# A change to a kernel

A Trainium2 kernel in raw Bass. Each change is traced through the code before it is run; then its result is given, and at the end why.

## The inputs

From the reference program:

~~~python
D_MODEL = 1024
BATCH = 1
SEQ = 512
DEPTH = 2
GRID_W = 64
CTX_LEN = 256
N_MIXERS = 2
N_ATTN_LAYERS = (DEPTH + 1) // 2
N_GLA_LAYERS = DEPTH // 2
ALPHA = (2.0 * DEPTH) ** 0.25
BETA = (8.0 * DEPTH) ** -0.25
LN_EPS = 1e-5
DIFF_HEADS = 8
DIFF_HEAD_DIM = D_MODEL // DIFF_HEADS // 2
Q_BLOCK = 128
ROPE_BASE = 10000.0
ROT_FREQS = DIFF_HEAD_DIM // 4
GLA_HEADS = 4
GLA_DK = D_MODEL // 2 // GLA_HEADS
GLA_DV = D_MODEL // GLA_HEADS
GLA_GATE_RANK = 16
GLA_TAU = 16.0
GLA_CHUNK = 64
N_EXPERTS = 16
N_GROUPS = 4
EXPERTS_PER_GROUP = N_EXPERTS // N_GROUPS
TOP_K = 2
D_EXPERT = D_MODEL // 2
MOE_BLOCK = 128
kernel_name = 'hybrid_diffattn_gla_grouped_moe_prefix'
_drawn_inputs = setup_inputs
def setup_inputs(seed: int = 0) -> dict:
    key = jax.random.key(seed)
    ks = jax.random.split(key, 24)
    def nrm(k, shape, scale):
        return jax.random.normal(k, shape, jnp.float32) * scale
    dk_tot = GLA_HEADS * GLA_DK
    dv_tot = GLA_HEADS * GLA_DV
    return {
        'x': nrm(ks[0], (BATCH, SEQ, D_MODEL), 1.0),
        'c': nrm(ks[1], (BATCH, D_MODEL), 1.0),
        'ctx': nrm(ks[2], (BATCH, CTX_LEN, D_MODEL), 1.0),
        'c_ctx': nrm(ks[3], (D_MODEL,), 1.0),
        'ada_w': nrm(ks[4], (DEPTH, D_MODEL, 6 * D_MODEL), D_MODEL ** -0.5),
        'ada_b': nrm(ks[5], (DEPTH, 6 * D_MODEL), 0.02),
        'ln_g': 1.0 + nrm(ks[6], (DEPTH, 2, D_MODEL), 0.02),
        'ln_b': nrm(ks[7], (DEPTH, 2, D_MODEL), 0.02),
        'attn_w_qkv': nrm(ks[8], (N_ATTN_LAYERS, D_MODEL, 3 * D_MODEL), D_MODEL ** -0.5),
        'attn_w_o': nrm(ks[9], (N_ATTN_LAYERS, D_MODEL, D_MODEL), BETA * D_MODEL ** -0.5),
        'attn_lambda': nrm(ks[10], (N_ATTN_LAYERS, 4, DIFF_HEAD_DIM), 0.1),
        'attn_subln_g': 1.0 + nrm(ks[11], (N_ATTN_LAYERS, 2 * DIFF_HEAD_DIM), 0.02),
        'gla_w_in': nrm(ks[12], (N_GLA_LAYERS, D_MODEL, 2 * dk_tot + 2 * dv_tot), D_MODEL ** -0.5),
        'gla_wg_down': nrm(ks[13], (N_GLA_LAYERS, 2, D_MODEL, GLA_GATE_RANK), D_MODEL ** -0.5),
        'gla_wg_up': nrm(ks[14], (N_GLA_LAYERS, 2, GLA_GATE_RANK, dk_tot), GLA_GATE_RANK ** -0.5),
        'gla_bg': nrm(ks[15], (N_GLA_LAYERS, 2, dk_tot), 0.1),
        'gla_norm_g': 1.0 + nrm(ks[16], (N_GLA_LAYERS, GLA_DV), 0.02),
        'gla_w_o': nrm(ks[17], (N_GLA_LAYERS, dv_tot, D_MODEL), BETA * dv_tot ** -0.5),
        'router_w': nrm(ks[18], (D_MODEL, N_EXPERTS), D_MODEL ** -0.5),
        'router_b': nrm(ks[19], (N_EXPERTS,), 0.01),
        'moe_w_gate': nrm(ks[20], (DEPTH, N_EXPERTS, D_MODEL, D_EXPERT), D_MODEL ** -0.5),
        'moe_w_up': nrm(ks[21], (DEPTH, N_EXPERTS, D_MODEL, D_EXPERT), D_MODEL ** -0.5),
        'moe_w_down': nrm(ks[22], (DEPTH, N_EXPERTS, D_EXPERT, D_MODEL), BETA * D_EXPERT ** -0.5),
    }
def setup_inputs(seed=0):
    import zlib
    import numpy as np
    out = dict(_drawn_inputs(seed))
    spreads = {}
    factors = {'attn_subln_g': 4.037, 'gla_bg': 2.956, 'gla_norm_g': 5.367}
    for name, (base, spread) in spreads.items():
        noise = np.random.default_rng([zlib.crc32(name.encode()), seed]).standard_normal(out[name].shape)
        drawn = base * np.exp(spread * noise) if base else spread * noise
        out[name] = jnp.asarray(drawn.astype(out[name].dtype))
    for name, factor in factors.items():
        out[name] = (out[name] * factor).astype(out[name].dtype)
    return out
~~~

## The kernel

This version passes the check below. Parts that the changes do not touch are left out, as marked.

~~~python
from contextlib import ExitStack
import math
import numpy as np
import concourse.bass as bass
from concourse import mybir
ALU = mybir.AluOpType
ACT = mybir.ActivationFunctionType
F32 = mybir.dt.float32
I32 = mybir.dt.int32
AX = mybir.AxisListType
P = 128
D = 1024
KC = D // P
SEQ, CTX = 512, 256
TOK = SEQ + CTX
LT, CT = SEQ // P, CTX // P
NT = LT + CT
ALPHA = 4.0 ** 0.25
EPS = 1e-5
HEADS, HD = 8, 64
# ... lines 21 to 29 left out
TILES = [NT, LT]
HB = P // 2
NTHR = TOK // HB
POS = NE // 2
RANK_AT = [0, 2, 5, 6, 9, 10, 13, 14, 1, 15, 12, 11, 8, 7, 4, 3]
MAXP = [31, 23]
PADB = MAXP[0] + 3
ROWC = 128
STREAM = [("ada", 0, j) for j in range(4)]
# ... lines 39 to 45 left out
GLA0 = len(STREAM)
# ... lines 47 to 76 left out
LAYER0_COUNTS = {
# ... lines 78 to 89 left out
    "y_all": 1,
    "scat": 192,
# ... lines 92 to 104 stand in the diff
    "lgk": 64,
    "ya_ld0": 64,
# ... lines 107 to 109 left out
def after(l, name, v):
    return v + (LAYER0_COUNTS[name] if l else 0)
def constants():
    ident = np.eye(P, dtype=np.float32)
# ... lines 114 to 129 left out
    cs = np.stack([np.cos(ang), np.sin(ang)], 1).astype(np.float32).reshape(P, 2 * SEQ)
# ... lines 131 to 135 left out
    row = np.zeros((P, ROWC), np.float32)
# ... lines 137 to 144 left out
def build(nc, a, out, consts, dumps=None):
    dumps = dumps or {}
    stack = ExitStack()
    with stack:
        def sb(name, cols, dt=F32, parts=P):
            return stack.enter_context(nc.sbuf_tensor(name, [parts, cols], dt))
        def sem(name):
            return stack.enter_context(nc.semaphore(name))
        def dram(name, shape, dt=F32):
            return nc.dram_tensor(name, shape, dt, kind="Internal").ap()
        ring = sb("ring", RING * SLOT)
        A0, A1, A2, A3 = (sb(f"arena{i}", NT * D) for i in range(4))
# ... lines 157 to 163 stand in the diff
        rowc = cst[:, 4 * P:4 * P + ROWC]
        thr, key0, rank_at, half0, jrow = (rowc[:, 0:NTHR], rowc[:, 12:28], rowc[:, 28:44], rowc[:, 44:60],
                                           rowc[:, 60:60 + MAXP[0]])
        modd = dram("mod_rows", [2, 2, 6 * D])
        pad = dram("expert_rows", [PADB * P, D])
        xsave = dram("x_between_layers", [SEQ, D])
        cur = [0]
        def take(n):
            cur[0] += n
            return sm[:, cur[0] - n:cur[0]]
        c_raw, c_act = take(16), take(16)
        modc = [take(32) for _ in range(2)]
# ... lines 176 to 179 left out
        bst, mv, sd, nmu = take(12), take(2), take(2), take(2)
        W2 = take(12)
# ... lines 182 to 187 stand in the diff
        tabI = idx32[:, 12:135]
        peI, ldI, finI = tabI[:, 0:62], tabI[:, 62:118], tabI[:, 118:123]
# ... lines 190 to 199 left out
        modc_ld = sem("mod_cols_loaded")
        xt_mm = sem("x_transposed")
        ht_l = sem("h_latent_ready")
        ht_c = sem("h_context_ready")
        S = {}
        for n in ("proj_mm", "qraw", "rot_mm", "rope_cos", "rope_done", "ctx_ev", "v_mm", "v_ev",
                  "sc_mm", "sc_half", "maxed", "exped", "pmix", "at_mm", "at_ev_lo", "at_ev_hi", "o_mm", "o_ev",
                  "lam_ld", "lam_a", "lam_b", "rms_sqrt", "dve", "act", "pool",
                  "cs_ld", "xres_ld", "routerw_ld",
# ... lines 209 to 222 stand in the diff
        X = [A2[:, :].rearrange("p (t n) -> p t n", t=NT), A1[:, :].rearrange("p (t n) -> p t n", t=NT)]
        qT = A2[:, 0:4 * TOK].rearrange("p (h t) -> p h t", h=4)
        kT = A2[:, 4 * TOK:8 * TOK].rearrange("p (h t) -> p h t", h=4)
        vA = A3[:, 0:NT * 512].rearrange("p (t n) -> p t n", t=NT)
        PR = [A3[:, NT * 512 + i * 2 * TOK:NT * 512 + (i + 1) * 2 * TOK].rearrange("p (m k) -> p m k", m=2) for i in range(2)]
# ... lines 228 to 233 left out
        ADAT = [[A3[:, 1024:1536]], [half1[:, 0, :], half1[:, 1, :]], [A0[:, 4096 + i * 512:4608 + i * 512] for i in range(3)]]
        ADAB = [[A3[:, 1536:2048]], [half1[:, 2, :], half1[:, 3, :]], [A0[:, 2048 + i * 512:2560 + i * 512] for i in range(3)]]
# ... lines 236 to 242 stand in the diff
        RT = A0[:, 2048:4096]
        xrow = A0[:, 0:D]
        xT = A0[:, D:2 * D].rearrange("p (c t) -> p c t", c=KC)
        gsil, gate = A0[:, 2 * D:2 * D + FE], A0[:, 2 * D + FE:3 * D]
        gT = A0[:, 3 * D:3 * D + FE].rearrange("p (c t) -> p c t", c=4)
        ysb = A0[:, 4 * D:5 * D]
# ... lines 249 to 255 stand in the diff
        R1 = A2[:, 0:LT * D].rearrange("p (t n) -> p t n", t=LT)
        QK = A3[:, 0:4096].rearrange("p (h k t) -> p h k t", h=GH, k=2)
        KX = A3[:, 4096:5120].rearrange("p (h t) -> p h t", h=GH)
# ... lines 259 to 262 left out
        LS = W0[:, 1536:3072].rearrange("p (d t) -> p d t", d=2)
# ... lines 264 to 266 left out
        VARO = A0[:, 1536:2048].rearrange("p (k t) -> p k t", k=4)
        VARD = [A0[:, 2048 + 768 * i:2816 + 768 * i].rearrange("p (k t) -> p k t", k=6) for i in range(2)]
        KXG = A0[:, 3584:4096].rearrange("p (d t) -> p d t", d=2)
# ... lines 270 to 275 left out
        def bcast_row(ap_1d, n):
            return ap_1d.unsqueeze(0).to_broadcast([P, n])
# ... lines 278 to 297 left out
        def expert_stream(eng, l, stream, passed):
            with eng.Fori(1, POS) as m:
                o = 28 * stream - 4
                e = eng.value_load(ldI[0:1, bass.ds(4 * m + o, 1)], min_val=2, max_val=NE - 1)
                for i, done in enumerate(("u_mm", "g_mm", "yd_mm")):
                    r = eng.value_load(ldI[0:1, bass.ds(4 * m + o + 1 + i, 1)], min_val=1, max_val=2 * MAXP[l])
                    eng.wait_ge(L[l][done], r)
                    eng.sem_inc(passed, 1)
                    expert_load(eng, l, i, e, stream)
# ... lines 307 to 325 left out
        def _(sp):
# ... lines 327 to 339 left out
            def store_rows(ph):
                sp.wait_ge(ada_row, (4, 12, 24)[ph])
                for i, tile in enumerate(ADAT[ph]):
                    for q in range(4):
                        l, js, ps = rows_of(ph, i, q)
                        dst = modd[l].rearrange("s (j q n) -> q s j n", q=4, n=P)[q, :, js, :]
                        sp.dma_start(dst, tile[ps, :].rearrange("p (j n) -> p j n", j=4)).then_inc(ada_st[ph], 16)
            def free(p):
                q = before(p)
                kind, l, j = STREAM[q]
                if kind == "moe":
# ... lines 351 to 357 stand in the diff
                    sp.wait_ge(L[1]["rows2_ld"], after(1, "rows2_ld", 48))
                elif kind == "wo":
                    last = turns(l).index(("o", TILES[l] - 1))
                    sp.wait_ge(L[l]["turn_use"], after(l, "turn_use", last + 1))
                else:
                    sp.wait_ge(ring_used, used_value(q))
            def issue(p):
                if p >= RING:
                    free(p)
# ... lines 367 to 372 stand in the diff
                src = a["x"][0][t * P:(t + 1) * P, :] if t < LT else a["ctx"][0][(t - LT) * P:(t - LT + 1) * P, :]
                sp.dma_start(xst[:, t, :], src).then_inc(x_ld, 16)
# ... lines 375 to 394 left out
            for i in (0, 1, 2):
                free(MOE0 + i)
                expert_load(sp, 0, i, 0, 0)
            store_rows(2)
# ... lines 399 to 418 stand in the diff
        def _(pe):
# ... lines 420 to 422 left out
            def ada(n, dst):
# ... lines 424 to 426 left out
                for c in range(KC):
                    for q in range(4):
# ... lines 429 to 445 stand in the diff
            pe.wait_ge(silu_c, 1)
            for n in range(4):
                if n >= 2:
# ... lines 449 to 455 stand in the diff
            for hg in range(2):
                base = 4 + 3 * hg
                if hg:
                    pe.wait_ge(S["o_ev"], NT * 4 * hg)
# ... lines 460 to 617 left out
            def moe(l):
# ... lines 619 to 630 left out
                pe.sem_inc(E["yd_mm"], 1)
# ... lines 632 to 636 left out
                with pe.Fori(0, MAXP[l]) as j:
                    with pe.If(j + 1 < nb):
# ... lines 639 to 674 left out
                        mm.then_inc(E["yd_mm"], 1)
            pe.wait_ge(S["o_ev"], 48)
            pe.wait_ge(ada_row, 24)
# ... lines 678 to 687 stand in the diff
                if h == 0:
# ... lines 689 to 691 left out
                    pe.wait_ge(S["gq_ev"], i - 1)
# ... lines 693 to 699 stand in the diff
                        mm = pe.matmul(bank[2 + i % 2][:, 0:CTX], w[:, c, h * P:(h + 1) * P], hT[:, c, SEQ:TOK],
                                       start=(c == 0), stop=(c == KC - 1))
                    mm.then_inc(S["gk_mm"], 1)
                if h == 3:
                    pe.wait_ge(S["gq_mm"], i + 1)
# ... lines 705 to 712 stand in the diff
            for c in range(KC):
                mm = pe.matmul(bank[1][0:64, 0:CTX], wdn[:, c, :], hT[:, c, SEQ:TOK], start=(c == 0), stop=(c == KC - 1))
# ... lines 715 to 826 left out
            for t in range(LT):
                outputs(GH - 1, t)
# ... lines 829 to 834 stand in the diff
            def link(ins):
                cnt[0] += 1
                ins.then_inc(S["act"], 1)
                act.wait_ge(S["act"], cnt[0])
# ... lines 839 to 848 stand in the diff
            act.activation(lam4[:, 2:4], lam4[:, 0:2], ACT.Exp).then_inc(S["lam_b"], 1)
            context_h(0)
            for hg in range(2):
                if hg:
                    act.wait_ge(S["o_mm"], NT * 4 * hg)
                    act.wait_ge(ada_st[1], 128)
                for i in range(8 * hg, 8 * hg + 8):
                    hb, dst = i % 4, (qT, kT)[(i % 8) // 4]
# ... lines 857 to 866 left out
                scale = float(HD) ** -0.5
# ... lines 868 to 946 left out
            def moe(l):
                E = L[l]
                act.wait_ge(E["tbl"], 1)
                nb = act.value_load(finI[0:1, 2:3], min_val=9, max_val=MAXP[l] + 1)
                def turned(j):
# ... lines 952 to 959 stand in the diff
                turned(0)
                act.dma_start(xrow, pad[P:2 * P, :]).then_inc(E["gath"], 16)
                with act.Fori(0, MAXP[l]) as j:
                    with act.If(j + 1 < nb):
                        for h in range(2):
                            act.wait_ge(E["g_mm"], 2 * j + h + 1)
                            act.activation(gsil[:, h * 256:(h + 1) * 256], gbank[h], ACT.Silu).then_inc(E["silu"], 1)
                        turned(j + 1)
# ... lines 968 to 1006 stand in the diff
            act.wait_ge(S["gd_mm"], 1)
            act.activation(gdT[0:64, 0:SEQ], bank[0][0:64, :], ACT.Copy)
            act.activation(gdT[0:64, SEQ:TOK], bank[1][0:64, 0:CTX], ACT.Copy).then_inc(S["gd_ev"], 1)
# ... lines 1010 to 1016 stand in the diff
                act.activation(dst, bank[6 + n % 2][:, :], ACT.Copy if j < 4 else ACT.Silu).then_inc(S["gv_ev"], 1)
# ... lines 1018 to 1033 left out
            bias = lambda n: bstot[:, n:n + 1]
# ... lines 1035 to 1118 left out
        def _(v):
            cnt = [0]
            def link(ins):
                cnt[0] += 1
                ins.then_inc(S["dve"], 1)
                v.wait_ge(S["dve"], cnt[0])
            def ada(n, src):
# ... lines 1126 to 1128 left out
                cols = slice((m % 4) * P, (m % 4 + 1) * P)
                if m == 0:
                    v.wait_ge(adab_ld[ph], 64 * len(ADAB[ph]))
# ... lines 1132 to 1141 stand in the diff
            v.memset(ADAB[0][0], 0.0).then_inc(S["init"], 1)
            for n in range(4):
# ... lines 1144 to 1148 left out
            for i in range(2):
                ins = v.tensor_tensor_reduce(out=Z[:, i * HD:(i + 1) * HD], in0=lv4[:, 2 * i, :], in1=lv4[:, 2 * i + 1, :], scale=1.0, scalar=0.0,
# ... lines 1151 to 1157 left out
            for hg in range(2):
                for i in range(8 * hg, 8 * hg + 8):
                    hb, dst = i % 4, (qT, kT)[(i % 8) // 4]
# ... lines 1161 to 1224 left out
            def rms_rows(l):
# ... lines 1226 to 1232 left out
                for t in range(n):
# ... lines 1234 to 1236 left out
                    g = normg[l].unsqueeze(1).to_broadcast([P, nh, w])
                    if t == 0:
# ... lines 1239 to 1246 stand in the diff
                link(v.reciprocal(sd[:, col:col + 1], sd[:, col:col + 1]))
                v.scalar_tensor_tensor(nmu[:, col:col + 1], mv[:, 0:1], -1.0, sd[:, col:col + 1], ALU.mult, ALU.mult
                                       ).then_inc(L[l][name_r], 1)
            def mixer_norm(l):
                for t in range(TILES[l]):
# ... lines 1252 to 1254 left out
                    v.wait_ge(L[l]["rows2_ld"], after(l, "rows2_ld", 48 if t < LT else 64))
                    for h in range(2):
                        ins = v.tensor_tensor(Z[:, h * 512:(h + 1) * 512], bank[4 * (t % 2) + h][:, :], gm[:, h * 512:(h + 1) * 512], ALU.mult)
                    ins.then_inc(L[l]["z_done"], 1)
# ... lines 1259 to 1265 stand in the diff
                m = n * 16
                Mv, PM, aff = RT[:, 0:m], RT[:, 96:112 + m], RT[:, 208:208 + m]
# ... lines 1268 to 1310 left out
            def route_2(l):
# ... lines 1312 to 1370 left out
                for s in range(2):
                    ins = v.tensor_reduce(pet[:, :, s], bj[:, s], AX.X, ALU.add)
# ... lines 1373 to 1380 left out
            def moe(l):
# ... lines 1382 to 1384 left out
                def turned(j):
                    v.wait_ge(E["xt"], j + 1)
# ... lines 1387 to 1392 stand in the diff
                        for h in range(2):
                            v.wait_ge(E["silu"], 2 * j + h + 1)
                            cols = slice(h * 256, (h + 1) * 256)
                            v.tensor_tensor(gate[:, cols], bank[3][:, cols], gsil[:, cols], ALU.mult).then_inc(E["gmul"], 1)
                        for h in range(2):
                            v.wait_ge(E["gt_mm"], 2 * j + h + 1)
                            v.tensor_copy(gT[:, 2 * h:2 * h + 2, :], gtbank[h].rearrange("p (c t) -> p c t", c=2)).then_inc(E["gt_ev"], 1)
# ... lines 1400 to 1425 stand in the diff
                v.wait_ge(S["ls_exp"], h + 1)
                bg = bgc[:, 4 * d + h:4 * d + h + 1]
# ... lines 1428 to 1430 left out
                for o, w in [(b * P, P) for b in range(4)] + [(SEQ, CTX)]:
                    src, dst = LS[:, d, o:o + w], gb[:, d, o:o + w]
                    if d:
                        src, dst = src[:, ::-1], dst[:, ::-1]
                    one = ones[:, 0:1].to_broadcast([P, w])
                    ins = v.tensor_tensor_scan(dst, one, src, 0.0, ALU.mult, ALU.add)
# ... lines 1437 to 1520 left out
            mixer_norm(1)
# ... lines 1522 to 1527 stand in the diff
            def link(ins):
                cnt[0] += 1
                ins.then_inc(S["pool"], 1)
                g.wait_ge(S["pool"], cnt[0])
# ... lines 1532 to 1534 left out
            for i in range(16):
                hb, dst = i % 4, (qT, kT)[(i % 8) // 4]
# ... lines 1537 to 1539 left out
                g.tensor_tensor(dst[:, hb, 0:SEQ], qraw[i % 2], cosT, ALU.mult).then_inc(S["rope_cos"], 1)
                if i % 8 == 7:
                    l = i // 8
# ... lines 1543 to 1549 stand in the diff
                w = (P, DV)[l]
                gsrc = (a["attn_subln_g"][0], a["gla_norm_g"][0])[l]
                g.dma_start(normg[l], gsrc.unsqueeze(0).to_broadcast([P, w])).then_inc(L[l]["rows_ld"], 16)
                g.dma_start(rwt, a["router_w"].rearrange("(p c) e -> p c e", c=KC)).then_inc(S["routerw_ld"], 16)
            def mixer_rows(l):
# ... lines 1555 to 1592 left out
                g.wait_ge(E["turn_use"], after(l, "turn_use", turns(l).index(("o", TILES[l] - 1)) + 1))
                for i in (1, 2):
                    expert_load(g, l, i, 1, 1)
            def dispatch(l):
# ... lines 1597 to 1604 stand in the diff
            def gate_weights():
                link(g.memset(wdn, 0.0))
                g.sem_inc(S["wz"], 1)
                for d in range(2):
# ... lines 1609 to 1656 stand in the diff
            dispatch(0)
# ... lines 1658 to 1705 left out
~~~

## The check

Each version is built for the chip and then run in the instruction-level simulator with its race detector on. The run must end, and the outputs must be finite and agree with the reference within bounds. A version can fail by a data race, a semaphore race, a deadlock, NaN or inf, wrong values, a read of memory that it has not written, or a refusal by the build. The simulator fills memory that was never written with NaN and refuses most reads of bytes that still belong to an earlier tile. The race detector takes semaphore waits and drains, with what follows from them, as order. Queue order serves between TensorE's matmuls and transposes, except in the row-tile case below; on another engine it does not order a compute instruction's write after an earlier compute instruction's read, whatever the distance. It also counts as data races, when nothing orders them, two engines on one PSUM bank and 32-partition quadrant, reads included; two matmuls from different row tiles of one tiling mode into one bank and quadrant; and two Pool instructions in which different Q7 cores both read or both write the same 16 partitions, the cores being counted from each operand's start partition. A wait on an engine's compute instruction covers its earlier compute instructions. Most reads of SBUF or PSUM bytes last written under another tensor's name are refused, padding included.

## Change 1, to the kernel above

~~~diff
--- before.py
+++ after.py
@@ -92,13 +92,14 @@
     "mask": 1,
     "rank_mm": 1,
     "dest": 1,
-    "xfin": 6,
+    "xfin": 4,
+    "diag": 1,
+    "pd_mm": 6,
     "z2_done": 6,
     "bn2": 6,
     "ln2_sqrt": 6,
     "ln2_r": 6,
     "ln2_n": 6,
-    "ya_scaled": 6,
     "rows_ld": 16,
     "rows2_ld": 64,
     "rows3_ld": 64,
@@ -157,7 +158,7 @@
         cst = sb("cst", 4 * P + ROWC)
         cs = sb("cos_sin_or_masks", 8 * P)
         U = sb("union_small", 1792)
-        sm = sb("small", 372)
+        sm = sb("small", 388)
         idx32 = sb("idx32", 140, I32)
         bank = [stack.enter_context(nc.psum_tensor(f"bank{i}", [P, 512], F32)) for i in range(8)]
         ident, rot, tri, ones = (cst[:, i * P:(i + 1) * P] for i in range(4))
@@ -182,6 +183,7 @@
         bgc = take(8)
         epst = take(1)
         rb = take(16)
+        lnc = take(16)
         bstot, etot = take(24), take(12)
         ctot = [8, 22]
         destI = idx32[:, 0:12]
@@ -209,14 +211,14 @@
                   "gq_mm", "gq_ev", "gk_mm", "gk_ev", "gv_mm", "gv_ev", "gd_mm", "gd_ev",
                   "gw_ld", "gu_mm", "ls_exp", "ls_done", "lv_arg", "lv_exp", "lv_mul", "lv_mm", "lv_ev",
                   "tl_exp", "tl_done", "kc_exp", "kc_done", "kc_mm", "kc_ev", "st_mm", "st_ev", "off_mm", "off_ev", "go_mm", "go_ev",
-                  "gss", "wz", "router_b_ld", "passed", "bg_ld", "xsave_st", "mask_ld", "init", "outst", "sp_passed"):
+                  "gss", "wz", "router_b_ld", "passed", "xsave_st", "mask_ld", "lnc_ld", "t2_mm", "h2", "init", "outst", "yfill"):
             S[n] = sem(n)
         L = [{n: sem(n) for n in LAYER0_COUNTS}]
         L.append(dict(L[0]))
         for l in range(2):
             L[l].update({n: sem(f"{n}{l}") for n in (
                 "tbl", "gath",
-                "xt", "xt_a", "xt_v", "g_mm", "u_mm", "silu", "gmul", "gt_mm", "gt_ev", "yd_mm", "y_a", "y_v", "y_st", "yfill")})
+                "xt", "xt_a", "xt_v", "g_mm", "u_mm", "silu", "gmul", "gt_mm", "gt_ev", "yd_mm", "y_a", "y_v", "y_st")})
         block = stack.enter_context(nc.Block())
         hT = A0[:, :].rearrange("p (c t) -> p c t", c=KC)
         xst = A1[:, :].rearrange("p (t n) -> p t n", t=NT)
@@ -236,7 +238,8 @@
         oT = [A0[:, i * D:(i + 1) * D].rearrange("p (c t) -> p c t", c=KC) for i in range(2)]
         HF = [[A1[:, t * D:(t + 1) * D] for t in range(NT)], [A2[:, t * D:(t + 1) * D] for t in range(LT)]]
         htmp = A0[:, 2 * D:3 * D]
-        gmc = A0[:, 5 * D:6 * D]
+        gmc = A3[:, 3 * D:4 * D]
+        lng2, lnb2 = A1[:, 0:D], A1[:, D:2 * D]
         scf, shf = A0[:, 4 * D:5 * D], A0[:, 5 * D:6 * D]
         gm, lng, lnb, Z = (A3[:, i * D:(i + 1) * D] for i in range(4))
         lamv = A3[:, 0:4 * HD]
@@ -249,7 +252,9 @@
         gbank = [bank[2][:, 0:256], bank[7][:, 0:256]]
         gtbank = [bank[4][:, 0:256], bank[2][:, 256:512]]
         YB = [A1, A2]
-        yab = [[YB[l][:, (2 * i + k) * D:(2 * i + k + 1) * D] for i in range(3) for k in range(2)] for l in range(2)]
+        yab = [[YB[l][:, i * D:(i + 1) * D] for i in range(6)] for l in range(2)]
+        yab[1] += [A0[:, 2 * D:3 * D], A0[:, 3 * D:4 * D]]
+        DIAG = [A3[:, 4 * D + k * P:4 * D + (k + 1) * P] for k in range(2 * NT + 1)]
         normg = [U[:, 256:256 + P], U[:, 256:256 + DV]]
         rwt = U[:, 0:128].rearrange("p (c n) -> p c n", c=KC)
         V1 = A1[:, :].rearrange("p (t n) -> p t n", t=NT)
@@ -351,7 +356,7 @@
                     i = j % 3
                     v = sp.value_load(finI[0:1, (0, 1, 2)[i]:(1, 2, 3)[i]], min_val=8, max_val=2 * MAXP[l] + 2)
                     sp.wait_ge(L[l][("u_mm", "g_mm", "yd_mm")[i]], v)
-                    sp.sem_inc(S["sp_passed"], 1)
+                    sp.sem_inc(S["passed"], 1)
                 elif kind == "gap":
                     sp.wait_ge(S["go_mm"], 16)
                     sp.wait_ge(S["xres_ld"], 16 * (NT + LT))
@@ -367,6 +372,8 @@
                 sp.dma_start(slot(p), src_of(p) if STREAM[p][0] != "moe" else None).then_inc(ring_ld[SLOT_OF[p]], 16)
             for p in range(4):
                 issue(p)
+            for k, name in enumerate(("ln_g", "ln_b")):
+                sp.dma_start(lnc[:, k * KC:(k + 1) * KC], a[name][0, 1].rearrange("(p c) -> p c", c=KC)).then_inc(S["lnc_ld"], 16)
             sp.wait_ge(S["init"], 2)
             load_bias(0)
             for t in range(NT):
@@ -399,20 +406,19 @@
             mod_cols(sp, 1, 2)
             for l in range(2):
                 for p in range(GLA0, MOEBASE[1] if l else GLA0):
-                    if p == GLA0 + 3:
-                        sp.wait_ge(L[0]["z2_done"], NT)
+                    if p == GLA0 + 2:
+                        sp.wait_ge(L[0]["pd_mm"], NT)
                     if STREAM[p][0] != "gap":
                         issue(p)
                     if p == GLA0:
                         sp.wait_ge(S["rope_done"], 16)
-                        for m in range(2):
-                            sp.wait_ge(L[m]["yfill"], 16)
+                        sp.wait_ge(S["yfill"], 32)
                         sp.dma_start(cs[:, :], consts[:, 4 * P + ROWC + 2 * SEQ:NCONST]).then_inc(S["mask_ld"], 16)
                 for i in range(3 if l else 0):
                     free(MOEBASE[l] + i)
                     expert_load(sp, l, i, 0, 0)
                 sp.wait_ge(L[l]["tbl"], 1)
-                expert_stream(sp, l, 0, S["sp_passed"])
+                expert_stream(sp, l, 0, S["passed"])
             for q in range(len(STREAM) - RING, len(STREAM)):
                 sp.wait_ge(ring_ld[SLOT_OF[q]], 16 * loads(q))
         @block.tensor
@@ -429,17 +435,38 @@
                         mm = pe.matmul(dst[32 * q:32 * q + 2, :], cw[:, c, :], w[:, c, q * P:(q + 1) * P],
                                        start=(c == 0), stop=(c == KC - 1))
                 mm.then_inc(ring_used, 1)
-            def transpose_x(l):
-                nl = X[0] if l else xst
+            def transpose_x():
                 for c in range(KC):
                     if c >= 3:
-                        pe.wait_ge(ht_l, KC * l + c - 2)
-                        pe.wait_ge(ht_c, KC * l + c - 2)
+                        pe.wait_ge(ht_l, c - 2)
+                        pe.wait_ge(ht_c, c - 2)
                     for t in range(NT):
                         b = bank[c % 3] if t < LT else bank[3 + c % 3]
                         o = (t % LT) * P
-                        mm = pe.transpose(b[:, o:o + P], nl[:, t, :].rearrange("p (q c) -> p c q", c=KC)[:, c, :], ident)
+                        mm = pe.transpose(b[:, o:o + P], xst[:, t, :].rearrange("p (q c) -> p c q", c=KC)[:, c, :], ident)
                     mm.then_inc(xt_mm, 1)
+            def fetched(l, t):
+                pe.wait_ge(L[l][f"ya_ld{t % 3}"], after(l, f"ya_ld{t % 3}", 32 * (t // 3 + 1)))
+            def weigh(t):
+                fetched(0, t)
+                if t == 0:
+                    pe.wait_ge(L[0]["diag"], 1)
+                if t >= 2:
+                    pe.wait_ge(L[0]["z2_done"], t - 1)
+                for h in range(2):
+                    for k in range(2):
+                        mm = pe.matmul(bank[4 + 2 * (t % 2) + h][:, :], DIAG[k * NT + t], yab[0][2 * (t % 3) + k][:, h * 512:(h + 1) * 512],
+                                       start=(k == 0), stop=(k == 1))
+                mm.then_inc(L[0]["pd_mm"], 1)
+            def turn_x(t):
+                pe.wait_ge(L[0]["ln2_n"], t + 1)
+                if t >= 2:
+                    pe.wait_ge(S["h2"], t - 1 if t < LT else t)
+                b = bank[0:2] if t in (0, 2) else bank[2:4]
+                for c in range(KC):
+                    mm = pe.transpose(b[c // 4][:, (c % 4) * P:(c % 4 + 1) * P],
+                                      X[0][:, t, :].rearrange("p (q c) -> p c q", c=KC)[:, c, :], ident)
+                mm.then_inc(S["t2_mm"], 1)
             pe.wait_ge(const_ld, 48)
             for i in range(2):
                 pe.transpose(bank[6 + i][:, 0:P], ident, ident)
@@ -449,7 +476,7 @@
                     pe.wait_ge(ada_row, n - 1)
                 ada(n, bank[6 + n % 2][:, 0:P])
             pe.wait_ge(x_ld, 16 * NT)
-            transpose_x(0)
+            transpose_x()
             pe.wait_ge(ht_l, KC)
             pe.wait_ge(ht_c, KC)
             k_blk = 0
@@ -678,10 +705,12 @@
             mixer_out(0)
             ranks(0)
             moe(0)
-            pe.wait_ge(L[0]["xfin"], NT)
-            transpose_x(1)
-            pe.wait_ge(ht_l, 2 * KC)
-            pe.wait_ge(ht_c, 2 * KC)
+            weigh(0)
+            weigh(1)
+            for t in range(LT):
+                weigh(t + 2)
+                turn_x(t)
+            pe.wait_ge(S["h2"], LT)
             for i in range(8):
                 part, h = divmod(i, 4)
                 p = GLA0 + part
@@ -693,7 +722,11 @@
                 for c in range(KC):
                     mm = pe.matmul(bank[i % 2][:, :], w[:, c, h * P:(h + 1) * P], hT[:, c, 0:SEQ], start=(c == 0), stop=(c == KC - 1))
                 mm.then_inc(S["gq_mm"], 1)
+                if i < CT:
+                    turn_x(LT + i)
                 if part:
+                    if h == 0:
+                        pe.wait_ge(S["h2"], NT)
                     if h >= 2:
                         pe.wait_ge(S["gk_ev"], h - 1)
                     for c in range(KC):
@@ -705,8 +738,8 @@
                     if part:
                         pe.wait_ge(S["gk_mm"], 4)
                     pe.sem_inc(ring_used, 1)
-            pe.wait_ge(S["gw_ld"], 64)
-            pe.wait_ge(S["wz"], 2)
+            pe.wait_ge(S["gw_ld"], 96)
+            pe.wait_ge(S["wz"], 1)
             pe.wait_ge(S["gq_ev"], 8)
             for c in range(KC):
                 pe.matmul(bank[0][0:64, :], wdn[:, c, :], hT[:, c, 0:SEQ], start=(c == 0), stop=(c == KC - 1))
@@ -829,6 +862,22 @@
             mixer_out(1)
             ranks(1)
             moe(1)
+            pe.wait_ge(L[1]["y_all"], after(1, "y_all", 1))
+            turned = pe.value_load(finI[0:1, 2:3], min_val=9, max_val=MAXP[1] + 1)
+            pe.wait_ge(L[1]["xt_a"], turned)
+            pe.wait_ge(L[1]["xt_v"], turned)
+            pe.wait_ge(L[1]["diag"], after(1, "diag", 1))
+            for t in range(LT):
+                for h in range(2):
+                    pe.matmul(bank[2 * t + h][:, :], DIAG[2 * LT], X[1][:, t, h * 512:(h + 1) * 512], start=True, stop=False,
+                              skip_group_check=True)
+            for t in range(LT):
+                fetched(1, t)
+                for h in range(2):
+                    for k in range(2):
+                        mm = pe.matmul(bank[2 * t + h][:, :], DIAG[k * LT + t], yab[1][2 * t + k][:, h * 512:(h + 1) * 512],
+                                       start=False, stop=(k == 1), skip_group_check=True)
+                mm.then_inc(L[1]["pd_mm"], 1)
         @block.scalar
         def _(act):
             cnt = [0]
@@ -839,10 +888,10 @@
             act.wait_ge(const_ld, 48)
             act.activation(c_act, c_raw, ACT.Silu).then_inc(silu_c, 1)
             def context_h(l):
-                act.wait_ge(modc_ld, 16 * 2 * (l + 1))
+                act.wait_ge(modc_ld, 16 * 2)
                 mvv = modc[l].rearrange("p (v s c) -> p v s c", v=2, s=2)
                 for c in range(KC):
-                    act.wait_ge(xt_mm, KC * l + c + 1)
+                    act.wait_ge(xt_mm, c + 1)
                     act.activation(hT[:, c, SEQ:TOK], bank[3 + c % 3][:, 0:CTX], ACT.Identity,
                                    bias=mvv[:, 0, 1, c:c + 1], scale=mvv[:, 1, 1, c:c + 1]).then_inc(ht_c, 1)
             act.wait_ge(S["lam_a"], 1)
@@ -952,8 +1001,7 @@
                     act.wait_ge(E["xt"], j + 1)
                     act.activation(xT[:, 4:8, :], bank[1][:, :].rearrange("p (c t) -> p c t", c=4), ACT.Copy).then_inc(E["xt_a"], 1)
                 act.sem_inc(E["y_a"], 1)
-                for m in range(2):
-                    act.wait_ge(L[m]["yfill"], 16)
+                act.wait_ge(S["yfill"], 32)
                 act.dma_start(pad[(PADB - 1) * P:, :], X[l][:, 0, :]).then_inc(E["y_st"], 16)
                 act.wait_ge(E["scat"], after(l, "scat", 32 * TILES[l]))
                 act.dma_start(xrow, pad[0:P, :]).then_inc(E["gath"], 16)
@@ -968,39 +1016,58 @@
                         act.dma_start(xrow, pad[bass.ds(j * P + 2 * P, P), :]).then_inc(E["gath"], 16)
                         act.wait_ge(E["yd_mm"], j + 2)
                         act.wait_ge(E["y_st"], 16 * (j + 1))
-                        act.activation(ysb[:, 0:512], bank[5][:, :], ACT.Copy).then_inc(E["y_a"], 1)
+                        if l == 0:
+                            act.activation(ysb[:, 0:512], bank[5][:, :], ACT.Copy).then_inc(E["y_a"], 1)
                         act.wait_ge(E["y_a"], j + 2)
                         act.wait_ge(E["y_v"], j + 2)
                         act.dma_start(pad[bass.ds(j * P, P), :], ysb).then_inc(E["y_st"], 16)
                 stores = act.value_load(finI[0:1, 3:4], min_val=16, max_val=16 * PADB)
                 act.wait_ge(E["y_st"], stores)
                 act.sem_inc(E["y_all"], 1)
-                n = TILES[l]
-                def scale(t):
-                    ya = yab[l][2 * (t % 3)]
-                    name = f"ya_ld{t % 3}"
-                    act.wait_ge(E[name], after(l, name, 32 * (t // 3 + 1)))
-                    act.activation(ya, ya, ACT.Copy, scale=W2[:, t:t + 1]).then_inc(E["ya_scaled"], 1)
-                scale(0)
-                scale(1)
-                for t in range(n):
+                def normal(t):
                     act.wait_ge(E["bn2"], after(l, "bn2", t + 1))
                     if t:
                         act.wait_ge(E["ln2_n"], after(l, "ln2_n", t))
                     act.activation(sd[:, 1:2], mv[:, 1:2], ACT.Sqrt, bias=epst).then_inc(E["ln2_sqrt"], 1)
                     act.wait_ge(E["ln2_r"], after(l, "ln2_r", t + 1))
-                    x = X[l][:, t, :]
-                    act.activation(x, x, ACT.Identity, bias=nmu[:, 1:2], scale=sd[:, 1:2]).then_inc(E["ln2_n"], 1)
-                    if t + 2 < n:
-                        scale(t + 2)
+                    if l == 0:
+                        x = X[0][:, t, :]
+                        act.activation(x, x, ACT.Identity, bias=nmu[:, 1:2], scale=sd[:, 1:2]).then_inc(E["ln2_n"], 1)
+                    else:
+                        for h in range(2):
+                            b = bank[2 * t + h][:, :]
+                            ins = act.activation(b, b, ACT.Identity, bias=nmu[:, 1:2], scale=sd[:, 1:2])
+                        ins.then_inc(E["ln2_n"], 1)
+                if l == 0:
+                    for t in range(NT):
+                        normal(t)
+                        if 1 <= t < LT:
+                            modulated(t - 1)
+                        if t == LT - 1:
+                            modulated(t)
+                else:
+                    for t in range(LT):
+                        normal(t)
+            def modulated(t):
+                s = 0 if t < LT else 1
+                mvv = modc[1].rearrange("p (v s c) -> p v s c", v=2, s=2)
+                if t == 0:
+                    act.wait_ge(S["lnc_ld"], 33)
+                act.wait_ge(S["t2_mm"], t + 1)
+                b = bank[0:2] if t in (0, 2) else bank[2:4]
+                for c in range(KC):
+                    ins = act.activation(hT[:, c, t * P:(t + 1) * P], b[c // 4][:, (c % 4) * P:(c % 4 + 1) * P], ACT.Identity,
+                                         bias=mvv[:, 0, s, c:c + 1], scale=mvv[:, 1, s, c:c + 1])
+                ins.then_inc(S["h2"], 1)
             mixer_out(0)
             moe(0)
-            context_h(1)
             for i in range(8):
                 part, h = divmod(i, 4)
                 act.wait_ge(S["gq_mm"], i + 1)
                 act.activation(QK[:, h, part, :], bank[i % 2][:, :], ACT.Copy, scale=(DK ** -0.5 if part == 0 else 1.0)
                                ).then_inc(S["gq_ev"], 1)
+                if i < CT:
+                    modulated(LT + i)
                 if part:
                     act.wait_ge(S["gk_mm"], h + 1)
                     act.activation(KX[:, h, :], bank[2 + i % 2][:, 0:CTX], ACT.Copy).then_inc(S["gk_ev"], 1)
@@ -1010,7 +1077,7 @@
             inv = 1.0 / TAU
             def project(n):
                 j, t = vr_tiles[n]
-                if j == 4 and t == 0:
+                if n == 0:
                     act.wait_ge(S["xsave_st"], 16 * LT)
                 act.wait_ge(S["gv_mm"], n + 1)
                 dst = (V1 if j < 4 else R1)[:, t, (j % 2) * 512:(j % 2 + 1) * 512]
@@ -1132,10 +1199,10 @@
                 one = 1.0 if j in (2, 3, 8, 9) else 0.0
                 v.scalar_tensor_tensor(ADAT[ph][m // 4][:, cols], src, one, ADAB[ph][m // 4][:, cols], ALU.add, ALU.add).then_inc(ada_row, 1)
             def latent_h(l):
-                v.wait_ge(modc_ld, 16 * 2 * (l + 1))
+                v.wait_ge(modc_ld, 16 * 2)
                 mvv = modc[l].rearrange("p (v s c) -> p v s c", v=2, s=2)
                 for c in range(KC):
-                    v.wait_ge(xt_mm, KC * l + c + 1)
+                    v.wait_ge(xt_mm, c + 1)
                     v.tensor_scalar(hT[:, c, 0:SEQ], bank[c % 3][:, :], mvv[:, 1, 0, c:c + 1], mvv[:, 0, 0, c:c + 1],
                                     ALU.mult, ALU.add).then_inc(ht_l, 1)
             v.memset(epst, EPS).then_inc(S["init"], 1)
@@ -1239,8 +1306,8 @@
                         v.wait_ge(L[l]["rows_ld"], after(l, "rows_ld", 16))
                     v.tensor_tensor(o, o, g, ALU.mult).then_inc(L[l]["on_rdy"], 1)
             def stats(l, t, x, name_bn, name_sqrt, name_r, col):
-                link(v.bn_stats(bst[:, 0:6], x[:, 0:512]))
-                link(v.bn_stats(bst[:, 6:12], x[:, 512:1024]))
+                link(v.bn_stats(bst[:, 0:6], x[0]))
+                link(v.bn_stats(bst[:, 6:12], x[1]))
                 v.bn_aggr(mv, bst.rearrange("p (k s) -> p k s", k=2)).then_inc(L[l][name_bn], 1)
                 v.wait_ge(L[l][name_bn], after(l, name_bn, t + 1))
                 v.wait_ge(L[l][name_sqrt], after(l, name_sqrt, t + 1))
@@ -1259,7 +1326,7 @@
                     v.wait_ge(L[l]["z_done"], after(l, "z_done", t + 1))
                     x = X[l][:, t, :]
                     link(v.scalar_tensor_tensor(x, x, ALPHA, Z, ALU.mult, ALU.add))
-                    stats(l, t, x, "bn", "ln_sqrt", "ln_r", 0)
+                    stats(l, t, (x[:, 0:512], x[:, 512:1024]), "bn", "ln_sqrt", "ln_r", 0)
             def route(l):
                 n = TILES[l]
                 E = L[l]
@@ -1387,6 +1454,24 @@
                     v.tensor_copy(xT[:, 0:4, :], bank[0][:, :].rearrange("p (c t) -> p c t", c=4)).then_inc(E["xt_v"], 1)
                 v.sem_inc(E["y_v"], 1)
                 turned(0)
+                n = TILES[l]
+                for k in range(2 * n):
+                    ins = v.tensor_scalar(DIAG[k], ident, W2[:, k:k + 1], None, ALU.mult)
+                if l:
+                    ins = v.tensor_scalar(DIAG[2 * n], ident, ALPHA, None, ALU.mult)
+                ins.then_inc(E["diag"], 1)
+                if l == 0:
+                    v.wait_ge(S["lnc_ld"], 32)
+                    v.wait_ge(modc_ld, 64)
+                    sh, sc = (modc[1][:, k * 16:(k + 1) * 16].rearrange("p (s c) -> p s c", s=2) for k in range(2))
+                    g, b = (lnc[:, k * KC:(k + 1) * KC].unsqueeze(1).to_broadcast([P, 2, KC]) for k in range(2))
+                    fold = bstot[:, 0:16].rearrange("p (s c) -> p s c", s=2)
+                    link(v.tensor_tensor(fold, sc, b, ALU.mult))
+                    link(v.tensor_tensor(sh, sh, fold, ALU.add))
+                    link(v.tensor_tensor(sc, sc, g, ALU.mult))
+                    v.sem_inc(S["lnc_ld"], 1)
+                else:
+                    v.wait_ge(E["rows3_ld"], after(l, "rows3_ld", 48))
                 with v.Fori(0, MAXP[l]) as j:
                     with v.If(j + 1 < nb):
                         v.wait_ge(E["u_mm"], j + 1)
@@ -1400,26 +1485,45 @@
                         turned(j + 1)
                         v.wait_ge(E["yd_mm"], j + 2)
                         v.wait_ge(E["y_st"], 16 * (j + 1))
-                        v.tensor_copy(ysb[:, 512:1024], bank[6][:, :]).then_inc(E["y_v"], 1)
-                n = TILES[l]
-                for t in range(n):
-                    x = X[l][:, t, :]
-                    ya, yb = yab[l][2 * (t % 3)], yab[l][2 * (t % 3) + 1]
-                    v.wait_ge(E["ya_scaled"], after(l, "ya_scaled", t + 1))
+                        if l == 0:
+                            v.tensor_copy(ysb[:, 512:1024], bank[6][:, :]).then_inc(E["y_v"], 1)
+                        else:
+                            v.tensor_tensor(ysb[:, 0:512], bank[5][:, :], gm[:, 0:512], ALU.mult).then_inc(E["y_a"], 1)
+                            v.tensor_tensor(ysb[:, 512:1024], bank[6][:, :], gm[:, 512:1024], ALU.mult).then_inc(E["y_v"], 1)
+            def combine_0():
+                E = L[0]
+                for t in range(NT):
+                    x, z, gr = X[0][:, t, :], yab[0][2 * (t % 3)], gm if t < LT else gmc
+                    v.wait_ge(E["pd_mm"], t + 1)
                     if t == 0:
-                        v.wait_ge(E["rows3_ld"], after(l, "rows3_ld", 64 if l == 0 else 48))
-                    link(v.scalar_tensor_tensor(ya, yb, W2[:, n + t:n + t + 1], ya, ALU.mult, ALU.add))
-                    v.tensor_tensor(ya, ya, gm if t < LT else gmc, ALU.mult).then_inc(E["z2_done"], 1)
-                    v.wait_ge(E["z2_done"], after(l, "z2_done", t + 1))
-                    link(v.scalar_tensor_tensor(x, x, ALPHA, ya, ALU.mult, ALU.add))
-                    stats(l, t, x, "bn2", "ln2_sqrt", "ln2_r", 1)
+                        v.wait_ge(E["rows3_ld"], 32)
+                    for h in range(2):
+                        cols = slice(h * 512, (h + 1) * 512)
+                        ins = v.tensor_tensor(z[:, cols], bank[4 + 2 * (t % 2) + h][:, :], gr[:, cols], ALU.mult)
+                    ins.then_inc(E["z2_done"], 1)
+                    v.wait_ge(E["z2_done"], t + 1)
+                    link(v.scalar_tensor_tensor(x, x, ALPHA, z, ALU.mult, ALU.add))
+                    stats(0, t, (x[:, 0:512], x[:, 512:1024]), "bn2", "ln2_sqrt", "ln2_r", 1)
+            def combine_1():
+                E = L[1]
+                def scaled(t):
+                    v.wait_ge(E["ln2_n"], after(1, "ln2_n", t + 1))
+                    for h in range(2):
+                        cols = slice(h * 512, (h + 1) * 512)
+                        ins = v.tensor_tensor(X[1][:, t, cols], bank[2 * t + h][:, :], lng[:, cols], ALU.mult)
+                    ins.then_inc(E["z2_done"], 1)
+                for t in range(LT):
+                    v.wait_ge(E["pd_mm"], after(1, "pd_mm", t + 1))
+                    stats(1, t, (bank[2 * t][:, :], bank[2 * t + 1][:, :]), "bn2", "ln2_sqrt", "ln2_r", 1)
+                    if t:
+                        scaled(t - 1)
+                scaled(LT - 1)
             rms_rows(0)
             mixer_norm(0)
             route(0)
             route_2(0)
             moe(0)
-            latent_h(1)
-            v.wait_ge(ht_l, 2 * KC)
+            combine_0()
             v.wait_ge(S["mask_ld"], 16)
             def log_sigmoid(h, d):
                 gb = GB[h % 2]
@@ -1522,6 +1626,7 @@
             route(1)
             route_2(1)
             moe(1)
+            combine_1()
         @block.gpsimd
         def _(g):
             cnt = [0]
@@ -1543,7 +1648,7 @@
                     g.wait_ge(S["v_mm"], NT * (l + 1))
                     w = slice(l * PADB // 2 * P, (l + 1) * PADB // 2 * P)
                     g.dma_start(pad[w, :].rearrange("(b p) n -> p b n", p=P),
-                                cs[:, :].unsqueeze(1).to_broadcast([P, PADB // 2, D])).then_inc(L[l]["yfill"], 16)
+                                cs[:, :].unsqueeze(1).to_broadcast([P, PADB // 2, D])).then_inc(S["yfill"], 16)
             def row(l, s, vec):
                 return bcast_row(modd[l][s, vec * D:(vec + 1) * D], D)
             def small_rows(l):
@@ -1597,8 +1702,7 @@
                 E = L[l]
                 n = TILES[l]
                 g.wait_ge(E["dest"], after(l, "dest", 1))
-                for m in range(2):
-                    g.wait_ge(L[m]["yfill"], 16)
+                g.wait_ge(S["yfill"], 32)
                 for k in range(2 * n):
                     g.indirect_dma_start(out=pad, out_offset=bass.IndirectOffsetOnAxis(ap=destI[:, k:k + 1], axis=0),
                                          in_=HF[l][k % n], in_offset=None).then_inc(E["scat"], 16)
@@ -1609,48 +1713,60 @@
                     g.dma_start(wdn[:, :, 32 * d:32 * d + RANK], a["gla_wg_down"][0, d].rearrange("(p c) r -> p c r", c=KC)).then_inc(S["gw_ld"], 16)
                     g.dma_start(wup[32 * d:32 * d + RANK, :], a["gla_wg_up"][0, d]).then_inc(S["gw_ld"], 16)
                 for d in range(2):
-                    g.dma_start(bgc[:, 4 * d:4 * d + 4], a["gla_bg"][0, d].rearrange("(h p) -> p h", p=P), allow_slow_non_contiguous=True).then_inc(S["bg_ld"], 16)
-                g.wait_ge(S["bg_ld"], 32)
-                g.sem_inc(S["wz"], 1)
+                    g.dma_start(bgc[:, 4 * d:4 * d + 4], a["gla_bg"][0, d].rearrange("(h p) -> p h", p=P), allow_slow_non_contiguous=True).then_inc(S["gw_ld"], 16)
             def moe(l):
                 E = L[l]
                 n = TILES[l]
                 g.wait_ge(E["tbl"], 1)
+                def passed():
+                    g.sem_inc(S["passed"], 1)
+                def final_rows(*dst):
+                    for to, name in zip(dst, ("ln_g", "ln_b")):
+                        g.dma_start(to, bcast_row(a[name][l, 1], D)).then_inc(E["rows3_ld"], 16)
+                g.dma_start(gm, row(l, 0, 5)).then_inc(E["rows3_ld"], 16)
+                if l == 0:
+                    g.dma_start(gmc, row(l, 1, 5)).then_inc(E["rows3_ld"], 16)
+                else:
+                    final_rows(lng, lnb)
                 if l == 0:
                     gate_weights()
                 expert_stream(g, l, 1, S["passed"])
                 last = g.value_load(finI[0:1, 4:5], min_val=16, max_val=16 * PADB)
                 g.wait_ge(E["gath"], last)
-                g.sem_inc(S["passed"], 1)
-                g.dma_start(gm, row(l, 0, 5)).then_inc(E["rows3_ld"], 16)
-                if l == 0:
-                    g.dma_start(gmc, row(l, 1, 5)).then_inc(E["rows3_ld"], 16)
-                g.dma_start(lng, bcast_row(a["ln_g"][l, 1], D)).then_inc(E["rows3_ld"], 16)
-                g.dma_start(lnb, bcast_row(a["ln_b"][l, 1], D)).then_inc(E["rows3_ld"], 16)
-                g.wait_ge(E["y_all"], after(l, "y_all", 1))
+                passed()
+                stored = g.value_load(finI[0:1, 3:4], min_val=16, max_val=16 * PADB)
+                g.wait_ge(E["y_st"], stored)
+                passed()
                 def fetch(t):
+                    i = 2 * (t if l else t % 3)
                     for k in range(2):
-                        g.indirect_dma_start(out=yab[l][2 * (t % 3) + k], out_offset=None, in_=pad,
+                        g.indirect_dma_start(out=yab[l][i + k], out_offset=None, in_=pad,
                                              in_offset=bass.IndirectOffsetOnAxis(ap=destI[:, k * n + t:k * n + t + 1], axis=0)
                                              ).then_inc(E[f"ya_ld{t % 3}"], 16)
-                fetch(0)
-                fetch(1)
-                fetch(2)
-                for t in range(n):
-                    x = X[l][:, t, :]
-                    if t + 3 < n:
-                        g.wait_ge(E["bn2"], after(l, "bn2", t + 1))
-                        fetch(t + 3)
-                    g.wait_ge(E["ln2_n"], after(l, "ln2_n", t + 1))
-                    if t == 0:
-                        g.wait_ge(E["rows3_ld"], after(l, "rows3_ld", 64 if l == 0 else 48))
-                    link(g.tensor_tensor(x, x, lng, ALU.mult))
-                    g.tensor_tensor(x, x, lnb, ALU.add).then_inc(E["xfin"], 1)
-                    g.wait_ge(E["xfin"], after(l, "xfin", t + 1))
-                    if l:
+                for t in range(LT - (l == 0)):
+                    fetch(t)
+                if l == 0:
+                    for t in range(3, NT):
+                        g.wait_ge(E["bn2"], t - 2)
+                        fetch(t)
+                    g.wait_ge(E["bn2"], LT)
+                    final_rows(lng2, lnb2)
+                    g.wait_ge(E["bn2"], NT)
+                    g.wait_ge(E["rows3_ld"], 64)
+                    for t in range(LT):
+                        x = X[0][:, t, :]
+                        g.wait_ge(S["t2_mm"], t + 1)
+                        link(g.tensor_tensor(x, x, lng2, ALU.mult))
+                        g.tensor_tensor(x, x, lnb2, ALU.add).then_inc(E["xfin"], 1)
+                        g.wait_ge(E["xfin"], t + 1)
+                        g.dma_start(xsave[t * P:(t + 1) * P, :], x).then_inc(S["xsave_st"], 16)
+                else:
+                    for t in range(LT):
+                        x = X[1][:, t, :]
+                        g.wait_ge(E["z2_done"], after(l, "z2_done", t + 1))
+                        g.tensor_tensor(x, x, lnb, ALU.add).then_inc(E["xfin"], 1)
+                        g.wait_ge(E["xfin"], after(l, "xfin", t + 1))
                         g.dma_start(out[0][t * P:(t + 1) * P, :], x).then_inc(S["outst"], 16)
-                    elif t < LT:
-                        g.dma_start(xsave[t * P:(t + 1) * P, :], x).then_inc(S["xsave_st"], 16)
             g.wait_ge(S["o_mm"], 48)
             g.wait_ge(S["o_ev"], 48)
             mixer_rows(0)
~~~

### Trace

1. Hunks in order.
- Counts: `xfin` 6→4; `diag` 1 and `pd_mm` 6 added; `ya_scaled` dropped.
- `sm` 372→388, `lnc = take(16)`.
- Semaphores: `yfill` and `passed` each become one; `bg_ld` folds into `gw_ld`; `lnc_ld`, `t2_mm`, `h2` added.
- `gmc` moves to A3[3D:4D]; `lng2, lnb2` on A1[0:2D]; `yab[1]` gains two A0 slots; `DIAG` on A3 from 4D.
- SP: lnc loads, gate on `pd_mm`. PE: `weigh`, `turn_x`, a layer 1 accumulation in banks 0..7.
- ACT: `normal`, `modulated`, wait on `xsave_st` at n == 0. DVE: DIAG, fold, `combine_0`, `combine_1`.
- Pool: row loads moved up, new `fetch` schedule, separate tails.

2. Small counts. The 16 added columns equal `take(16)`. Layer 0 gives `xfin` 4 (`for t in range(LT)`), `pd_mm` 6 and `rows3_ld` 16+16+32 = 64, all equal to the table. `gw_ld` gets 4·16 + 2·16 = 96, the PE's wait; `wz` gets 1. `yfill` gets 32 from two DMAs and every printed wait asks 32. `passed` is incremented by SP and Pool, and no printed line waits on it. DIAG ends at 4096 + 13·128 = 5760 of 6144.

3. Could layer 0 deadlock? `weigh(0)`, `weigh(1)`, then `weigh(2)` waits `z2_done` 1; `turn_x(0)` waits `ln2_n` 1. ACT runs `normal(0)`, `normal(1)`, `modulated(0)` (`t2_mm` 1). `weigh(3)` needs `ya_ld0` 64, from `fetch(3)` after `bn2` 1, and `z2_done` 2. The last turn, `weigh(5)`, needs `fetch(5)` after `bn2` 3 and `z2_done` 4, then `turn_x(3)` needs `h2` 2, supplied by `modulated(1)`. ACT then reaches `modulated(2)`, `modulated(3)`, giving `h2` 4 for the projections. No cycle.

4. Do the layer 0 banks collide? `weigh` uses 4..7. `fetch` follows `g.wait_ge(E["y_st"], stored)`, each store follows `y_a` and `y_v` at j+2, and those cover the earlier ACT and DVE reads of banks 0..7. `turn_x` uses 0:2 for t = 0, 2, else 2:4; the waits are `h2` 1, 2, 4, 5 for t = 2, 3, 4, 5, each past the previous user's evacuation. Projection i = 4 into bank 2 waits `h2` 6. This closes.

5. Are the aliases in layer 0 safe? QK overwrites gm (A3[0:512]) at i = 0, but ACT finished `normal(5)` after `bn2` 6, so all gm and gmc reads are over. Z's readers precede `tbl`, so gmc may load. lng2, lnb2 overwrite yab slots 0, 1, last used at t = 3; `g.wait_ge(E["bn2"], LT)` is past that. Pool multiplies x in place after `t2_mm` t+1, when the transposes have read it. V1 overwrites A1 only after `xsave_st` 64, now at n == 0. hT over A0: the last `gath` is awaited by Pool before any fetch, hence before `modulated`.

6. Is the folded modulation right? `fold = sc*b`, `sh += fold`, `sc *= g` gives xhat·(g·sc) + (b·sc + sh). `lnc` uses "(p c)", the same split as `turn_x`. The last operation is linked before `v.sem_inc(S["lnc_ld"], 1)`; ACT waits 33, reachable only with both loads and this increment. Correct.

7. Layer 1 evacuation: `y_a` has one ACT `sem_inc` and DVE increments. ACT's wait at j+2 needs them all, and DVE waits `y_st` 16(j+1) before the next. gm, lng and lnb are loaded before the loop by the wait 64+48 = 112, the full total. The output is ALPHA·x plus weighted rows already multiplied by gm, matching the old formula.

8. Layer 1 banks 0..7: PE waits `y_all`, then `xt_a` and `xt_v` at nb; `turned` runs once plus nb−1 times, so nb is reached. The first matmul per bank has start=True, later ones accumulate, one group per bank. ACT normalises banks 2t, 2t+1 after `bn2`, and DVE reads them after `ln2_n`. Ordered.

9. Layer 1 fetches. Slots are `i = 2 * (t if l else t % 3)`: 0,1; 2,3; 4,5; 6,7. The last pair is A0[2D:4D], whose gsil, gate and gT users ended before `y_st` reached `stored`. The data buffers are distinct. The semaphore, however, stays `E[f"ya_ld{t % 3}"]`: t = 0 and t = 3 both name `ya_ld0`. Does anything separate those two?

10. Lines: `for t in range(LT - (l == 0)): fetch(t)` runs t = 0, 1, 2, 3 in layer 1, with no wait between. Layer 0 leaves `ya_ld0` at 64. `fetch(0)` adds two DMAs of 16 and `fetch(3)` two more, ending at 128. PE's `fetched(1, 0)` waits `after(1, "ya_ld0", 32 * (0 // 3 + 1))` = 96. With all four in flight, 96 can be made of part of `fetch(0)` and part of `fetch(3)`.

11. Could queue order save it? All are Pool DMAs, but the Trainium skill's page on DMA bandwidth and descriptors says DMAs through the same engine are not ordered in completion, nothing orders them across the 16 engines, and two in flight on one semaphore can let a wait pass early. In layer 0 `fetch(3)` waits `bn2` 1, which follows `pd_mm` 1 and so PE's wait on the first 32. Layer 1 has no such wait; PE signals nothing back to Pool before `fetch(3)`. The suspicion stands. `ya_ld1` and `ya_ld2` have one tile each in layer 1 and are sound.

12. The consequence: PE may read `yab[1][0]` or `yab[1][1]` before they land, and the wait on 96 is met by increments of different DMAs. The fault lies in the waits on every schedule, since neither wait nor drain orders `fetch(3)`'s increments after that wait or after those of `fetch(0)`. The other places closed, apart from unseen placements such as W0, wdn and wup. A data race on yab follows from the same cause, but the shared semaphore is the direct fault. Expected: a semaphore race on `ya_ld0` in layer 1.

Verdict before the run: it fails with a semaphore race (chance of passing: 12 in 100).

### Result

The version failed with a semaphore race.

~~~text
SemaphoreRace: PE (I-4424) waits for semaphore $222 ya_ld0 >= 96, which can be met by Pool (I-8888) (incremented it to 80), Pool (I-8891) (incremented it to 96) and also by Pool (I-8906) (incremented it to 112), Pool (I-8909) (incremented it to 128): on hardware the wait may pass after either.
~~~

## Trying a fix

Steps 9 to 12 found this. PE's wait for 96 is `fetched(1, 0)`; Pool's 80 and 96 are `fetch(0)`, and its 112 and 128 are `fetch(3)`. The repair must order `fetch(3)` after the counted increments, which one Pool wait does without another semaphore.

~~~diff
--- before.py
+++ after.py
@@ -1745,4 +1745,6 @@
                                              ).then_inc(E[f"ya_ld{t % 3}"], 16)
                 for t in range(LT - (l == 0)):
+                    if t == 3:
+                        g.wait_ge(E["ya_ld0"], after(l, "ya_ld0", 32))
                     fetch(t)
                 if l == 0:
~~~

Only layer 1 reaches t == 3. Pool then waits for 64 + 32 = 96, which only the two DMAs of `fetch(0)` can complete, so the increments to 112 and 128 follow all those that PE's wait counts. Those DMAs need nothing further from Pool, so no cycle arises, and the final count stays 128. The remaining risk is a second fault that this one hid, most likely in the buffers reused in layer 1. Chance of passing: 82 in 100.

The patched version passed the check.

The pass confirms that the wait before `fetch(3)` removes the race on `ya_ld0` and that no further fault shows; the patched version was not run on a chip. It cures the fault and gives up part of the overlap: `fetch(3)` is issued only after tile 0 has landed. "The repair must order `fetch(3)` after the counted increments" is too strict: order after PE's wait, through `pd_mm`, or a semaphore of its own would also do.

## Why change 1 failed

An increment that a wait did not count, and that could meet it in place of a counted one, is safe only when it is ordered after that wait, or after the increments that the wait counted. The Trainium skill's page on DMA bandwidth and descriptors gives the ground: with two DMAs in flight on one semaphore, a wait can pass before the earlier one has landed. A chip could therefore feed stale rows of `yab[1]` to the matmul. Before the change, `fetch(t + 3)` was issued only after `bn2` of tile t, which followed the wait on tile t's load.

The trace in hindsight. Steps 9 to 11 decided it: one semaphore for tiles 0 and 3, no wait between their loads, and a target that both can help to fill.

The patched version's pass settles the doubts on layout, banks and fold for the simulator. Placements of W0, wdn and wup rested on left-out lines.

To carry over. When a change gives a prefetched tile its own buffer and drops the wait before its load, and the earlier tile's wait on a shared semaphore does not count the new load's increments, check that its DMAs have their own semaphore, or that they are issued only after the earlier tile's load has landed or its wait has passed.
